# A change to a kernel

A Trainium2 kernel in raw Bass. Each change is traced through the code before it is run; then its result is given, and at the end why.

## The inputs

From the reference program:

~~~python
D_MODEL = 2048
BATCH = 1
SEQ = 256
DEPTH = 1
EPS = 1e-6
HEAD_DIM = 128
GLA_HEADS = 4
GLA_DK = 64
GLA_DV = 128
GLA_GATE_RANK = 16
GLA_TAU = 16.0
GLA_CHUNK = 64
DIL_HEADS = 12
DIL_PATTERNS = ((128, 1), (512, 4), (2048, 16))
ROPE_THETA = 500000.0
ROPE_DIM = HEAD_DIM // 4
MASK_VALUE = -1e30
PEER_HEADS = 8
PEER_NKEYS = 128
PEER_NEXPERTS = PEER_NKEYS * PEER_NKEYS
PEER_QDIM = 256
PEER_TOPK = 16
PEER_TOKEN_BLOCK = 128
GLA_QK_W = GLA_HEADS * GLA_DK
GLA_V_W = GLA_HEADS * GLA_DV
DIL_W = DIL_HEADS * HEAD_DIM
MIX_W = GLA_V_W + DIL_W
IN_SPLITS = (GLA_QK_W, GLA_QK_W, GLA_V_W, GLA_GATE_RANK, GLA_GATE_RANK, GLA_V_W, DIL_W, DIL_W, DIL_W)
IN_W = sum(IN_SPLITS)
DEPTH_2 = 2
EXPAND = 2
D_INNER = EXPAND * D_MODEL
PLE_DIM = 256
N_MIXERS = 2
POOL_WINDOWS = (2, 4, 8, 16)
N_POOL_GROUPS = len(POOL_WINDOWS)
POOL_GROUP_DIM = D_INNER // N_POOL_GROUPS
LRU_HEADS = 16
LRU_BLOCK = D_INNER // LRU_HEADS
CONV_WIDTH = 4
LRU_C = 8.0
RMS_EPS = 1e-6
def setup_inputs(seed=0):
    out = dict(first_inputs(seed))
    for name, value in second_inputs(seed + 1).items():
        if name != "x":
            out[name + "_2"] = value
    return out
def setup_inputs(seed=0):
    import zlib
    import numpy as np
    out = dict(_drawn_inputs(seed))
    spreads = {}
    factors = {'gla_bias_f': 3.072,
     'gla_bias_b': 2.828,
     'gla_out_g': 10.739,
     'q_norm_g': 6.163,
     'k_norm_g': 5.665,
     'conv_b_2': 3.192,
     'lru_ba_2': 61.381,
     'lru_bx_2': 36.427,
     'g_ple_in_2': 15.799,
     'norm2_g': 9.599,
     'g_post_2': 3.086,
     'pool_b_2': 3.018,
     'pool_scale_2': 4.132,
     'g_ple_out_2': 3.058}
    for name, (base, spread) in spreads.items():
        noise = np.random.default_rng([zlib.crc32(name.encode()), seed]).standard_normal(out[name].shape)
        drawn = base * np.exp(spread * noise) if base else spread * noise
        out[name] = jnp.asarray(drawn.astype(out[name].dtype))
    for name, factor in factors.items():
        out[name] = (out[name] * factor).astype(out[name].dtype)
    return out
~~~

## The kernel

This version passes the check below. Parts that the changes do not touch are left out, as marked.

~~~python
import itertools
import concourse.bass as bass
from concourse import mybir
F32 = mybir.dt.float32
FR = mybir.dt.float32r
U32 = mybir.dt.uint32
F16 = mybir.dt.float16
ALU = mybir.AluOpType
ACT = mybir.ActivationFunctionType
AX = mybir.AxisListType
T = 256
D = 2048
KD = 16
NRAW = 3
NSPL = 3
PARTS = [(0, 72), (72, 56)]
NB = 4
NC = 4
NQ = T // NB
NG = 16
NEG = -3.0e38
GATE_SCALE = 16384.0
VECS = [
# ... lines 24 to 28 left out
VOFF = {}
# ... lines 30 to 33 left out
NVEC = _n
SETS = {"logexp": "natural_log_exp_and_others", "gelu": "gelu_apprx_tanh_and_others",
        "sigmoid": "sigmoid_and_others"}
C_GLA = 0
C_ATT = C_GLA + 13
C_WO = C_ATT + 36
C_Q = C_WO + 16
# ... lines 41 to 44 left out
C_L = [C_U1 + 56]
C_O = [C_L[0] + 80]
C_E = [C_O[0] + 32]
C_G = [C_E[0] + 2]
# ... lines 49 to 52 left out
NCH = C_G[1] + 16
LEAD = [4, 7]
O_END = [[C_O[l] + (LEAD[l] + i if i < LEAD[l] else 2 * i + 1) for i in range(16)] for l in range(2)]
EXTRA = {C_E[0] + 1: 3, C_E[1] + 1: 3, C_WO + 3: 2, C_L[0] + 1: 0, C_G[0] + 1: 0, C_G[0] + 2: 1, C_L[1] + 1: 0, C_L[1] + 3: 1, C_G[1] + 1: 0, C_G[1] + 2: 1}
C_DOWN = [C_D0, C_D1]
C_UP = [C_U0, C_U1]
class Steps:
    def __init__(self, sem, names):
        self.sem, self.names, self.k = sem, list(names), 0
        self.value = {n: i + 1 for i, n in enumerate(self.names)}
        assert len(self.value) == len(self.names)
    def one(self, name):
        assert self.names[self.k] == name, (name, self.names[self.k])
        self.k += 1
        return 1
    def at(self, name):
        return self.value[name]
def build(nc, d, out):
    place = {"at": 640}
    def put(name, shape, dt=F32):
        size = 2 if dt == F16 else 4
        for x in shape[1:]:
            size *= x
        t = nc.alloc_sbuf_tensor_at(name, shape, dt, offset=place["at"])
        place["at"] += (size + 31) // 32 * 32
        assert place["at"] <= 229368, (name, place["at"])
        return t
    def sem(name):
        return nc.alloc_semaphore(name)
    XT = put("XT", [128, KD, T])
    def stream():
        place["at"] += (704 - place["at"]) % 1024
    stream()
    A = put("A", [128, KD, 2, T], FR)
    place["at"] += 64
    RAW = put("RAW", [128, NRAW, 2048])
    WH = put("WH", [128, NSPL, 2048], FR)
    WL = put("WL", [128, NSPL, 2048], FR)
    VEC = put("VEC", [128, NVEC])
    ONES = put("ONES", [128, 128])
    IDENT = put("IDENT", [128, 128])
    SQ = put("SQ", [128, 2, T])
    R = put("R", [128, T])
    TMP = put("TMP", [128, 2, T])
# ... lines 97 to 99 left out
    M = put("M", [128, KD, 2, T], FR)
    MB = put("MB", [128, 2, T])
    GM = put("GM", [128, 2, 128])
    RC = put("RC", [32, 2, T])
    SCM = put("SCM", [128, T])
    UPW = put("UPW", [32, 512])
    GD = put("GD", [32, T])
    gla = [place["at"]]
    GQ = put("GQ", [128, 2, T])
    GK = put("GK", [128, 2, T])
    GV = put("GV", [128, 4, T])
    GR = put("GR", [128, 4, T])
    gla.append(place["at"])
    QKV = put("QKV", [128, 3, 3, T])
    BL = put("BL", [128, 4, 4])
    DC = put("DC", [128, 4, 4])
    gla.append(place["at"])
    VN = put("VN", [128, 4, 2, 128])
    KN = put("KN", [128, 4, 2, 128])
    SS = put("SS", [128, 4, 3, 128])
# ... lines 120 to 125 left out
    SQH = put("SQH", [128, 2 * T], FR)
    SQL = put("SQL", [128, 2 * T], FR)
    ONES_R = M[:, 15, 0, 0:128]
    place["at"] = gla[0]
    place["at"] += (768 - place["at"]) % 1024
    WX_HIGH = put("WX_HIGH", [128, 2048], FR)
# ... lines 132 to 134 left out
    WX_LOW = put("WX_LOW", [128, 2048], FR)
# ... lines 136 to 139 left out
    ACC = put("ACC", [128, T])
    place["at"] = base
    GA = put("GA", [128, 72, T])
    I1H = put("I1H", [128, T], F16)
    GTH = put("GTH", [128, T], F16)
    I2T = put("I2T", [128, T])
    GTT = put("GTT", [128, T])
    IOTA = put("IOTA", [128, 128])
    peer = place["at"]
    TV = put("TV", [128, 2, 16, 16])
    TI = put("TI", [128, 2, 16, 16], U32)
    TF = put("TF", [128, 16, 16])
    BV = put("BV", [128, 8, 16])
    BPI = put("BPI", [128, 128], U32)
    BPX = put("BPX", [128, 2, 128], U32)
    BPF = put("BPF", [128, 2, 128])
    CD = put("CD", [128, 16, 16])
    IX = put("IX", [128, 3, 128])
    ES = SP8[:, 0, 0:16]
    IOTA4 = put("IOTA4", [128, 128, NB], F16)
    IOTAH = put("IOTAH", [128, 128], F16)
    GTL = put("GTL", [128, T], F16)
    RE = put("RE", [128, 2, 128, NB], F16)
    CB = put("CB", [128, 2, 2, NB, 128], F16)
    ROW_H, ROW_L = [None, None], [None, None]
# ... lines 165 to 172 left out
    CO = put("CO", [128, NC, 2, T], FR)
    place["at"] = base
    P = put("P", [128, 2, 2, T], FR)
    PT = put("PT", [128, 2, T])
    Y = put("Y", [128, 32, 2, T], FR)
    late = place["at"]
    DD = put("DD", [128, 8, 2, T], FR)
    ZS = put("ZS", [128, 4, T])
    INV = put("INV", [128, 4, 16])
    UP = put("UP", [128, 3, 16 + T])
    place["at"] = late
    UCS = put("UCS", [128, 2, 4, T])
    ZBS = put("ZBS", [128, 2, 4, T])
    RG = put("RG", [128, 4, T])
    IG = put("IG", [128, 4, T])
    place["at"] = late
    OO = put("OO", [128, 16, T])
    place["at"] = base + 4096 + 2048
    YQ = put("YQ", [128, 32, 2, T])
    WX = []
    for x in range(2):
        place["at"] = base + 4096 + 2048 + 30720 * x + 64
        both = put(f"WX{x}", [128, 2, 2048], FR)
# ... lines 196 to 198 left out
    both = put("WXA", [128, 2, 2048], FR)
    WX.append((both[:, 0, :], both[:, 1, :]))
    place["at"] = base
    UQ = put("UQ", [128, 2, 4 + T])
    place["at"] = base + 4096 + 2048 + 49152
    EE = put("EE", [128, 16, T])
    BANK = [nc.alloc_psum_tensor(f"PS{i}", [128, 512], F32) for i in range(8)]
    QY = GA[:, 40:56, :]
    SK = GA[:, 32:40, :].rearrange("p n t -> p (n t)").rearrange("p (c k) -> p c k", c=16)
    SC = GA[:, 56:72, :].rearrange("p n t -> p (n t)").rearrange("p (a c k) -> p a c k", a=2, c=16)
    BB, LS, E1, E2 = (XT[:, 4 * i:4 * i + 4, :] for i in range(4))
    KS = LS
    XF = XT[:, :, :].rearrange("p k t -> p (k t)")
    ST = XF.rearrange("p (s j t) -> p s j t", s=2, t=NG)
    GRING = [x.rearrange("p (s g j t) -> p s g j t", s=2, g=T // NG, t=NG)
             for x in (XF, GA[:, 56:72, :].rearrange("p n t -> p (n t)"))]
    x_away = nc.dram_tensor("x_away", (128, KD * T), F32).ap()
    gates_away = nc.dram_tensor("gates_away", (128, T // NG, 128, NG), F32).ap()
    SM = TMP[:, :, :].rearrange("p s (a c) -> p s a c", a=2)
    SB = {0: SB0, 2: GA[:, 56:72, :], 4: OO, 6: EE, 8: OO}
    IDENT_H = IDENT[:, :].bitcast(F16)
    def vec(name, i=0, p0=0, p1=128):
        o = VOFF[name] + i
        return VEC[p0:p1, o:o + 1]
    order = []
    win = d["w_in"]
# ... lines 225 to 232 left out
    def down_part(p):
        return [down[j] for j in range(PARTS[p][0], sum(PARTS[p]))]
    def up_part(p):
        return [up[:, j, :] for j in range(PARTS[p][0], sum(PARTS[p]))]
    order += down_part(0) + up_part(0) + down_part(1) + up_part(1)
    w2 = d["w_in_2"]
# ... lines 239 to 261 left out
    s_vec, s_gain = sem("vec_landed"), sem("first_gain_landed")
# ... lines 263 to 280 left out
    s_acc = sem("squares_added")
    s_sum = sem("squares_summed")
    s_r = sem("r_made")
    s_sp8 = [sem("sp8_act"), sem("sp8_dve")]
# ... lines 285 to 292 left out
    bank, need, EV, EVA = {}, {}, {}, {}
    held = {}
    def plan(key, b, by, value):
        bank[key], need[key] = b, held.get(b)
        held[b] = (by, value)
    n_ev = n_eva = 0
    def up_bank(p, q):
        return 4 * (1 - p) + q if q < 4 else 4 * p + (C_UP[p] + q) % 4
    acc0, acc1 = {}, {}
    for m in range(10):
        acc0[m] = acc1[m - 1] if m else 0
        acc1[m] = acc0[m] + (14 if m % 2 else 4)
    def plan_dve(key, b):
        nonlocal n_ev
        n_ev += 1
        EV[key] = n_ev
        plan(key, b, s_ev, n_ev)
# ... lines 310 to 347 left out
    PIECES = {"gate": [(0, 2), (2, 4), (4, 6), (6, 8), (8, 12), (12, 16)],
              "lru": [(0, 1), (1, 2), (2, 4), (4, 8), (8, 12), (12, 16)],
              "last": [(8, 12), (12, 14), (14, 16)]}
    LAST_SCALE = [(0, 2), (2, 4), (4, 8)]
    LAST_BANKS = [bank[C_G[1] + i] for i in range(9, 13)]
    UPD = {("gate", 0): 0, ("lru", 0): 6, ("gate", 1): 12, ("last", 1): 18}
    ENDS = [(12, 16, (i,)) for i in range(4)]
    POOL_ENTRY = [(0, 14, (0, 1)), (14, 16, (0,)), (14, 16, (1,)), (0, 16, (2,)), (0, 8, (3,)), "sums", (8, 16, (3,)),
                  (0, 16, (4,))]
    GATE_ENTRY = [(0, 4, (0,)), (0, 4, (1,)), (4, 8, (0, 1)), (0, 8, (2,)), (8, 12, (0, 1, 2)), (0, 12, (3,))] + ENDS + [
        (0, 5, (4,)), "sums", (5, 16, (4,))]
    LRU_ENTRY = [(0, 12, (0, 1, 2, 3))] + ENDS + [(0, 2, (4,)), "sums", (2, 16, (4,))]
    def two(names):
        return [[(x, h) for h in range(w, 12, 2) for x in names] for w in range(2)]
    ap_n = two(("ss", "vt", "qk", "pt", "pv"))
    aa_n = two(("sq", "sh", "ln", "rs", "vn", "e0", "e1", "pt"))
# ... lines 364 to 367 left out
    AP = [Steps(sem(f"att_pe{w}"), ap_n[w]) for w in range(2)]
    AA = [Steps(sem(f"att_act{w}"), aa_n[w]) for w in range(2)]
    AD = [Steps(sem(f"att_dve{w}"), ad_n[w]) for w in range(2)]
    GP = Steps(sem("gla_pe"), ["up", "vt0", "vt1", "kt0", "kt1"] + [(x, k) for k in range(3) for x in ("sp", "st")]
               + [(x, h) for h in range(4) for x in ("sc0", "sc1", "o", "ss")])
    GS = Steps(sem("gla_act"), ["abs", "exp", "ln", "E1", "E2", "DC", "vn0", "vn1", "kn0", "kn1"]
               + [(x, h) for h in range(4) for x in ("er", "ot", "sq", "ln", "rs")])
    GL = Steps(sem("gla_dve"), ["z", "ls0", "ls", "scan", "bl", "rv", "bb", "ks"]
# ... lines 376 to 379 left out
    TP = Steps(sem("topk_pe"), [("sc", q, a) for q in range(4) for a in range(2)] + [("tr", a) for a in range(2)])
    TS = Steps(sem("topk_act"), [("sc", q, a) for q in range(4) for a in range(2)]
               + [x for a in range(2) for x in (("ex", a), ("ix", a, 0), ("ix", a, 1), ("ix", a, 2), ("ix", a, 3))])
    TD = Steps(sem("topk_dve"), [(s, a, hc) for q in range(4) for a in range(2) for hc in range(4 * q, 4 * q + 4)
# ... lines 384 to 394 left out
    SETTLE = {C_WO + 4, C_Q + 3, C_D0 + 3, gate_at[1] + 2, gate_at[16] + 1, gate_at[33] + 2, gate_at[48] + 1,
              gate_at[63] + 1, C_D0 + 69, C_D1 + 2, C_D1 + 4, C_L[0] + 7, C_L[0] + 9, C_L[0] + 24, C_L[0] + 44, C_L[0] + 64, C_G[0] + 7, C_L[1] + 7,
              C_L[1] + 19, C_L[1] + 37, C_L[1] + 55, C_G[1] + 7}
    s_gelu, s_row, s_col = sem("gelu_made"), sem("row_gates_made"), sem("column_onehots_made")
    s_iotas, s_gtl, s_eq = sem("half_iotas_made"), sem("gates_low_made"), sem("row_onehots_made")
    s_gate, s_gev, s_times = sem("gates_in_psum"), sem("gates_evacuated"), sem("gates_applied")
    s_ch, s_cl = sem("coef_high_made"), sem("coef_low_made")
    n_gelu = {}
    for p in range(2):
        for jj in range(PARTS[p][1]):
            n_gelu[p, jj] = len(n_gelu) + 1
    n_gin, n_in = {}, [0, 0]
    for p in range(2):
        for r in range(PARTS[p][1] // 8):
            n_in[r % 2] += 1
            n_gin[p, r] = n_in[r % 2]
    n_coef, coef_used = {}, {}
    for p in range(2):
        for i in range(PARTS[p][1]):
            n_coef[p, i] = len(n_coef) + 1
            coef_used[n_coef[p, i]] = C_UP[p] + i + 1
    L0 = Steps(sem("pool_dve"), ["up0"]
               + [x for g in range(4) for x in
                  [y for i in range(8) for y in [("s", g, i, k) for k in range(g + 1)]
                   + [(s, g, i) for s in ("df", "fx", "fy", "hi", "lo")]]
                  + [(s, g, i) for i in range(8) for s in ("zm", "hy", "ly")]])
    ENTRY_LEAD = (5, 6, 6, 7)
    POOL_LEAD = (5, 6, 6, 7, 7, 8)
    GATE_LEAD = {i: i + 3 + (i > 12) for i in range(4, 15)}
    s_silu = sem("silu_made")
    RECUR_END = [(0,), (1,), (2, 3), (4,), (5, 6), (7, 8)]
    RECUR_DVE = [(0,), (1,), (2, 3), (4,), (5, 6, 7), (8,)]
    L1 = Steps(sem("lru_dve"), ["u0"] + [(s, g, i) for g in range(8) for j in range(5)
                                         for s, i in (("lo", j - 1), ("c2", j), ("c1", j), ("c0", j)) if 0 <= i < 4])
    LA = Steps(sem("lru_act"), [(s, g, i) for g in range(8) for j in range(5)
                                for s, i in (("c3", j), ("hi", j - 1)) if 0 <= i < 4])
    RD = Steps(sem("recur_dve"), [(x, g) for g in range(8) for x in ("ui", "v", "us", "sc", "zy", "lo")])
    RA = Steps(sem("recur_act"), [(x, g) for g in range(8) for x in ("rg", "ig", "th", "ex", "q", "mx", "sr", "hi")])
    def sp_program(e):
        x4 = d["xt"].rearrange("p (k t) -> p k t", k=KD)
        def piece(i):
            e.dma_start(XT[:, 4 * i:4 * i + 4, :], x4[:, 4 * i:4 * i + 4, :]).then_inc(s_xt[i], 16)
        def put_const(name, dst, src):
            e.dma_start(dst, src).then_inc(s_const[name], 16)
        def constants():
            put_const("ones", ONES[:, :], d["ones"][:, :])
            put_const("gla_up", UPW[:, :], d["gla_up"][:, :])
            put_const("scan", SCM[:, :], d["c_scan"][:, :])
            put_const("ident", IDENT[:, :], d["ident"][:, :])
            put_const("gmask", GM[:, :, :], d["c_gmask"].rearrange("p (a t) -> p a t", a=2))
            put_const("rope", RC[:, :, :], d["c_rope"].rearrange("p (a t) -> p a t", a=2))
            put_const("bias", MB[:, :, :], d["c_bias"].rearrange("p (a t) -> p a t", a=2))
        p2 = d["p_2"].rearrange("p (l k t) -> p l k t", l=2, k=2)
        w = VOFF["norm1_g"]
        e.dma_start(VEC[:, w:w + KD], d["vecs"][:, w:w + KD]).then_inc(s_gain, 16)
        piece(0)
        e.dma_start(RAW[:, 0, 0:1024], order[0][:, 0:1024]).then_inc(s_rawa[0], 16)
        piece(1)
        e.dma_start(RAW[:, 1, 0:1024], order[1][:, 0:1024]).then_inc(s_rawa[1], 16)
        e.dma_start(RAW[:, 0, 1024:2048], order[0][:, 1024:2048]).then_inc(s_raw[0], 16)
        piece(2)
        e.dma_start(RAW[:, 1, 1024:2048], order[1][:, 1024:2048]).then_inc(s_raw[1], 16)
        piece(3)
        for c in range(2, NCH):
            if c == NRAW + 1:
                e.dma_start(VEC[:, KD:NVEC], d["vecs"][:, KD:NVEC]).then_inc(s_vec, 16)
                constants()
            if c >= NRAW:
                e.wait_ge(s_lo, c - NRAW + 1)
            e.dma_start(RAW[:, c % NRAW, :], order[c]).then_inc(s_raw[c % NRAW], 16)
            if c == C_L[0] + 4:
                e.wait_ge(s_used, C_L[0])
                e.dma_start(INV[:, :, :], d["c_inv"].rearrange("p (g t) -> p g t", g=4)).then_inc(s_const["inv"], 16)
                e.dma_start(PT[:, :, :], p2[:, 0]).then_inc(s_pt[0], 16)
            if c == C_L[1] + 4:
                e.wait_ge(s_pl, 1)
                e.dma_start(PT[:, :, :], p2[:, 1]).then_inc(s_pt[1], 16)
        o4 = out.rearrange("p (k t) -> p k t", k=KD)
        for q in range(4):
            if q == 3:
                e.wait_ge(s_upd, UPD["last", 1] + 1)
                e.dma_start(o4[:, 8:12, :], XT[:, 8:12, :]).then_inc(s_out, 16)
            e.wait_ge(s_fx, q + 1)
            e.dma_start(o4[:, 2 * q:2 * q + 2, :], XT[:, 2 * q:2 * q + 2, :]).then_inc(s_out, 16)
        for x in (1, 2):
            k0, k1 = PIECES["last"][x]
            e.wait_ge(s_upd, UPD["last", 1] + x + 1)
            e.dma_start(o4[:, k0:k1, :], XT[:, k0:k1, :]).then_inc(s_out, 16)
        e.wait_ge(s_out, 112)
    def block(e, ps, c, b, x, k, first, last):
        wh, wl = W_HIGH[c][:, b * 128:b * 128 + 128], W_LOW[c][:, b * 128:b * 128 + 128]
        e.matmul(ps, wh, x[:, k, 0, :], start=first, stop=False, skip_group_check=True)
        e.matmul(ps, wh, x[:, k, 1, :], start=False, stop=False, skip_group_check=True)
        return e.matmul(ps, wl, x[:, k, 0, :], start=False, stop=last, skip_group_check=True)
    def psum(key):
        return BANK[bank[key]][:, 0:T]
    def wait_bank(e, key):
        if need[key]:
            e.wait_ge(*need[key])
    def settle(e, b):
        e.matmul(BANK[b][:, T:T + 32], IDENT_H[:, 0:128], IDENT_H[:, 128:160], start=True, stop=True,
                 skip_group_check=True)
    def tile(e, c, x):
        wait_bank(e, c)
        e.wait_ge(s_lo, c + 1)
        if c in SETTLE:
            settle(e, bank[c])
        for b in range(16):
            ins = block(e, psum(c), c, b, x, b, b == 0, b == 15)
            if b == 15:
                ins.then_inc(s_used, 1)
            yield b
    def summed(e, m):
        if m == 0:
            e.wait_ge(s_const["ones"], 16)
        else:
            e.wait_ge(s_r, 2 * m - 1)
        if m in (4, 8):
            e.wait_ge(s_eva, EVA[m // 4 - 1, 1, 3])
        if m == 2:
            e.wait_ge(s_ev, EV["up", 1, [up_bank(1, q) for q in range(8)].index(4)])
        e.wait_ge(s_acc, acc1[m])
        if m % 2:
            e.matmul(BANK[4][:, 0:T], ONES[:, :], ACC[:, :], start=True, stop=False)
            e.wait_ge(s_sq, 16 * m + 16)
            e.matmul(BANK[4][:, 0:T], ONES[:, :], SQ[:, 1, :], start=False, stop=True).then_inc(s_sum, 1)
        else:
            for i in range(2):
                ins = e.matmul(BANK[4][:, 0:T], ONES[:, :], SB[m][:, i, :], start=(i == 0), stop=(i == 1))
            ins.then_inc(s_sum, 1)
    def entering(e, m, N, c0, steps):
        ready = -1
        for step in steps:
            if step == "sums":
                summed(e, m)
                continue
            k0, k1, tiles = step
            for k in range(k0, k1):
                for i in tiles:
                    if k == 0:
                        wait_bank(e, c0 + i)
                    if (c0, i) == (C_L[1], 3) and k == 0:
                        e.wait_ge(s_half, 1)
                    elif k == (8 if (c0, i) == (C_L[1], 3) else 0):
                        e.wait_ge(s_lo, c0 + i + 1)
                    if k > ready:
                        e.wait_ge(s_al, 16 * N + k + 1)
                        ready = k
                    ins = block(e, psum(c0 + i), c0 + i, k, A, k, k == 0, k == 15)
                    if k == 15:
                        ins.then_inc(s_used, 1)
    def gla_pe(e, s):
        if s == 0:
            e.wait_ge(s_r, 2)
            e.wait_ge(s_ev, EV[C_GLA])
            e.wait_ge(s_const["gla_up"], 16)
            for n in range(4):
                ins = e.matmul(BANK[3 + n // 2][:, (n % 2) * T:(n % 2) * T + T], UPW[:, n * 128:n * 128 + 128],
                               GD[:, :], start=True, stop=True, skip_group_check=True)
            ins.then_inc(GP.sem, GP.one("up"))
        if s in (7, 8):
            src, nm = ((GV, "vt"), (KS, "kt"))[s - 7]
            if s == 7:
                e.wait_ge(s_const["ident"], 16)
                e.wait_ge(GL.sem, GL.at("z"))
                e.wait_ge(s_ev, EV[C_GLA + 8])
            else:
                e.wait_ge(GL.sem, GL.at(("ks", 3)))
            for hf in range(2):
                if s == 8:
                    e.wait_ge(GS.sem, GS.at(f"vn{hf}"))
                for m in range(2):
                    for tb in range(2):
                        ins = e.transpose(BANK[3 + hf][:, (2 * m + tb) * 128:(2 * m + tb) * 128 + 128],
                                          src[:, 2 * hf + m, tb * 128:tb * 128 + 128], IDENT[:, :])
                ins.then_inc(GP.sem, GP.one(f"{nm}{hf}"))
        if s in (9, 10, 11):
            k = s - 9
            b = BANK[3 + k % 2]
            if k < 2:
                e.wait_ge(GS.sem, GS.at("kn1"))
            else:
                e.wait_ge(GL.sem, GL.at(("st", 0, 3)))
            for n in range(4):
                c = k if n < 2 else 3 - k
                if n == 2:
                    ins.then_inc(GP.sem, GP.one(("sp", k)))
                    e.wait_ge(GP.sem, GP.at(("sp", k)))
                i, tb, p0 = n % 2, c // 2, 64 * (c % 2)
                for hh in range(2):
                    ins = e.matmul(b[64 * hh:64 * hh + 64, n * 128:n * 128 + 128],
                                   KN[p0:p0 + 64, n, tb, 64 * hh:64 * hh + 64], VN[p0:p0 + 64, 2 * i + hh, tb, :],
                                   start=True, stop=True, skip_group_check=True)
            ins.then_inc(GP.sem, GP.one(("st", k)))
        if 12 <= s < 28:
            h, w = (s - 12) // 4, (s - 12) % 4
            i, hp = h // 2, 64 * (h % 2)
            if w == 0:
                if h == 0:
                    e.wait_ge(GL.sem, GL.at(("st", 2, 3)))
                else:
                    e.wait_ge(GS.sem, GS.at(("ln", h - 1)))
                for tb in range(2):
                    for dr in range(2):
                        n = 2 * dr + i
                        ins = e.matmul(BANK[3][:, tb * T + dr * 128:tb * T + dr * 128 + 128],
                                       E2[hp:hp + 64, n, tb * 128:tb * 128 + 128],
                                       E1[hp:hp + 64, n, tb * 128:tb * 128 + 128], start=True, stop=True,
                                       skip_group_check=True)
                    ins.then_inc(GP.sem, GP.one((f"sc{tb}", h)))
            if w == 1:
                bo = BANK[4]
                e.wait_ge(GL.sem, GL.at(("ad1", h)))
                if h:
                    e.wait_ge(GS.sem, GS.at(("sq", h - 1)))
                for tb in range(2):
                    e.matmul(bo[:, tb * 128:tb * 128 + 128], VN[:, h, tb, :], SM[:, tb, 0, :], start=(tb == 0),
                             stop=False, skip_group_check=True)
                for dr in range(2):
                    n = 2 * dr + i
                    for k in range(3):
                        c = k + 1 if dr == 0 else 2 - k
                        ins = e.matmul(bo[:, 64 * c:64 * c + 64], SS[hp:hp + 64, n, k, :],
                                       E1[hp:hp + 64, n, 64 * c:64 * c + 64], start=False, stop=False,
                                       skip_group_check=True)
                ins.then_inc(GP.sem, GP.one(("o", h)))
            if w == 2:
                e.wait_ge(GS.sem, GS.at(("sq", h)))
                e.matmul(BANK[3][:, 0:T], ONES[:, :], BB[:, h, :], start=True, stop=True).then_inc(
                    GP.sem, GP.one(("ss", h)))
    def att_pe(e, x, h):
        w, s = h % 2, h % 3
        if x == "p0":
# ... lines 628 to 630 left out
            else:
                e.wait_ge(s_ones, 1)
            e.matmul(BANK[5][:, :], ONES_R, SQH[:, :], start=True, stop=False)
            e.matmul(BANK[5][:, :], ONES_R, SQL[:, :], start=False, stop=True).then_inc(
                AP[w].sem, AP[w].one(("ss", h)))
            e.wait_ge(s_ev, EV[C_ATT + 3 * h + 2])
# ... lines 637 to 643 left out
        if x == "p2":
            e.wait_ge(AD[w].sem, AD[w].at(("r3", h)))
            e.wait_ge(AA[w].sem, AA[w].at(("vn", h)))
            for qt in range(2):
                ins = e.matmul(BANK[6][:, qt * T:qt * T + T], QKV[:, s, 0, qt * 128:qt * 128 + 128], QKV[:, s, 1, :],
                               start=True, stop=True, skip_group_check=True)
            ins.then_inc(AP[w].sem, AP[w].one(("qk", h)))
        if x == "p3":
# ... lines 652 to 664 left out
    def pe_first(e):
        e.wait_ge(s_zero, 1)
        for i in range(5):
            e.matmul(BANK[4][:, :], SQ[:, 0, 0:128], SQ[:, :, :].rearrange("p a t -> p (a t)"), start=True, stop=True)
        for i, k0, k1 in ((0, 0, 8), (1, 0, 8), (0, 8, 12), (1, 8, 12), (0, 12, 16), (1, 12, 16), (2, 0, 8), (2, 8, 16)):
            if k0 == 0:
# ... lines 671 to 728 left out
    def pe_query(e):
        e.wait_ge(s_al, 16 + 15)
        for c in range(C_Q, C_Q + 16):
            for b in tile(e, c, A):
                if c == C_Q and b == 14:
                    summed(e, 1)
                    e.wait_ge(s_al, 32)
                if c >= C_Q + 4 and (c - C_Q) % 4 < 2 and b == 7:
                    topk_pe(e, (c - C_Q) // 4 - 1, (c - C_Q) % 4)
    def topk_pe(e, q, a):
        if q == 0 and a == 0:
            e.wait_ge(s_const["sub_keys"], 16)
        e.wait_ge(s_ev, EV[C_Q + 4 * q + 3])
        n = 2 * q + a
        if n >= 2:
            e.wait_ge(TS.sem, n - 1)
        for c in range(4):
            hc = 4 * q + c
            ins = e.matmul(BANK[5 + n % 2][:, c * 128:c * 128 + 128], QY[:, hc, a * 128:a * 128 + 128], SK[:, hc, :],
                           start=True, stop=True, skip_group_check=True)
        ins.then_inc(TP.sem, TP.one(("sc", q, a)))
    def topk_index_pe(e, a):
        e.wait_ge(TD.sem, TD.at(("g2", a)))
        e.wait_ge(TS.sem, TS.at(("ix", 0, 3) if a else ("sc", 3, 1)))
        for c in range(3):
            ins = e.transpose(BANK[7][:, c * 128:c * 128 + 128], IX[:, c, :], IDENT[:, :])
        ins.then_inc(TP.sem, TP.one(("tr", a)))
    def gates_pe(e, q):
        n, s, h = q // 2, q // 2 % 2, q % 2
        e.wait_ge(s_row, n + 1)
        e.wait_ge(s_col, n + 1)
        if q >= 2:
            e.wait_ge(s_gev, q - 1)
        for k in range(NB):
            g = BANK[5 + h][:, k * 128:k * 128 + 128]
            e.matmul(g, ROW_H[n >= 8][:, s, h, :, k], CB[:, s, h, k, :], start=True, stop=False, skip_group_check=True)
            ins = e.matmul(g, ROW_L[n >= 8][:, s, h, :, k], CB[:, s, h, k, :], start=False, stop=True,
                           skip_group_check=True)
        ins.then_inc(s_gate, 1)
    def down_pe(e, p):
        for jj in range(PARTS[p][1]):
            c = C_DOWN[p] + jj
            qs = [q for q in range(NQ) if p == 0 and gate_at[q] == c]
            for b in tile(e, c, A):
# ... lines 773 to 780 left out
                if qs and b == (8 if qs[0] < 16 else 9):
                    settle(e, 4)
    def up_pe(e, p):
        n = PARTS[p][1]
# ... lines 785 to 798 left out
    def pe_peer(e):
        down_pe(e, 0)
        up_pe(e, 0)
        down_pe(e, 1)
        up_pe(e, 1)
# ... lines 804 to 820 left out
    def wait_y(e, l, k):
        if l == 0:
            e.wait_ge(L0.sem, L0.at(("ly", k // 8, k % 8)))
        else:
            e.wait_ge(RD.sem, RD.at(("lo", k // 4)))
    def pe_oproj(e, l):
        c0, n = C_O[l], LEAD[l]
        for hf in range(2):
            for i in range(n):
# ... lines 830 to 835 left out
                if hf == 0 and i == 1:
                    settle(e, bank["o", l, i])
                for b in range(16):
                    if i == 0:
# ... lines 840 to 867 left out
    def pe_gate(e, l):
        c0, m = C_G[l], 5 + 4 * l
        entering(e, m - 1, 3 + 2 * l, c0, GATE_ENTRY)
        for c in range(c0 + 5, c0 + 16):
            for _ in tile(e, c, A):
                pass
        if l:
            pe_last(e, m)
        else:
            summed(e, m)
    def pe_last(e, m):
        for q in range(4):
            if q == 1:
                summed(e, m)
            e.wait_ge(s_ev, EV[C_G[1] + 9 + q])
            e.matmul(BANK[LAST_BANKS[q]][:, :], IDENT[:, :], XT[:, 2 * q:2 * q + 2, :].rearrange("p a t -> p (a t)"),
                     start=True, stop=False)
        for q in range(4):
            e.wait_ge(s_em, 6 + (1, 2, 3, 3)[q])
            e.matmul(BANK[LAST_BANKS[q]][:, :], IDENT[:, :], EE[:, 2 * q:2 * q + 2, :].rearrange("p a t -> p (a t)"),
                     start=False, stop=True).then_inc(s_fin, 1)
    def pe_lru(e):
        c0 = C_L[1]
# ... lines 891 to 943 left out
    def first_high(e, c, b):
        e.wait_ge(s_raw[c] if b or c == 2 else s_rawa[c], 16)
        w = slice(1024 * b, 1024 * b + 1024)
        e.activation(W_HIGH[c][:, w], RAW[:, c, w], ACT.Copy).then_inc(s_hi if b else s_hia, 1)
    def hi_to(e, c):
        while at_hi["n"] <= min(c, NCH - 1):
            hi(e, at_hi["n"])
            at_hi["n"] += 1
    def square(e, m, k, src):
        if m % 2:
            if k >= 2:
                e.wait_ge(s_acc, acc0[m] + max(1, k - 2))
            dst = SQ[:, k % 2, :]
        else:
            dst = SB[m][:, k, :]
        e.activation(dst, src, ACT.Square).then_inc(s_sq, 1)
    def a_high(e, N, k, gain):
        if k == 0 and N:
            e.wait_ge(s_used, a_free[N])
        if k == 8 and N in (3, 5):
            e.wait_ge(s_used, C_E[N // 2 - 1] + 2)
        e.activation(A[:, k, 0, :], XT[:, k, :], ACT.Copy, scale=gain).then_inc(s_ah, 1)
    def norm(e, m, loaded=False):
        if not loaded:
            e.preload_act_table_set(SETS["logexp"])
        e.wait_ge(s_sum, m + 1)
        if m in r_last:
            e.wait_ge(*r_last[m])
        if m == 0:
            e.wait_ge(s_vec, 16)
        e.activation(R[:, :], BANK[4][:, 0:T], ACT.Ln, bias=vec("eps"), scale=1.0 / D).then_inc(s_r, 1)
        e.wait_ge(s_r, 2 * m + 1)
        e.activation(R[:, :], R[:, :], ACT.Exp, scale=-0.5).then_inc(s_r, 1)
# ... lines 977 to 1051 left out
    def act_first(e):
# ... lines 1053 to 1069 left out
        e.wait_ge(s_const["ones"], 16)
        e.activation(ONES_R, ONES[:, :], ACT.Copy).then_inc(s_ones, 1)
        for c in range(C_GLA + 3, C_ATT):
            hi_to(e, c + 2)
# ... lines 1074 to 1087 left out
    def act_out(e):
# ... lines 1089 to 1100 left out
        hi_to(e, C_Q + 2)
        norm(e, 1, loaded=True)
    def act_query(e):
        e.wait_ge(s_al, 32)
        e.dma_start(x_away, XF).then_inc(s_xout, 16)
        e.wait_ge(s_used, C_Q)
        e.dma_start(IOTA[:, :], d["c_iota"][:, :]).then_inc(s_const["iota"], 16)
        e.dma_start(SK[:, :, :], d["sub_keys"].rearrange("p (c k) -> p c k", c=16)).then_inc(s_const["sub_keys"], 16)
        for c in range(C_Q, C_Q + 16):
            hi_to(e, c + 2)
            if c >= C_Q + 4 and (c - C_Q) % 4 < 2:
                topk_scores(e, (c - C_Q) // 4 - 1, (c - C_Q) % 4)
    def topk_scores(e, q, a):
        e.wait_ge(TP.sem, TP.at(("sc", q, a)))
        e.activation(SC[:, a, 4 * q:4 * q + 4, :], BANK[5 + a][:, :].rearrange("p (c k) -> p c k", c=4),
                     ACT.Copy).then_inc(TS.sem, TS.one(("sc", q, a)))
    def gates_out(e, q):
        w, s = q % 4, q // 4 % 2
        e.wait_ge(s_gate, q + 1)
        if w == 0 and q >= 8:
            e.wait_ge(s_gout[s], 16 * (q // 8))
        if q == 0:
            e.wait_ge(s_xout, 16)
        e.activation(ST[:, s, :, w * NB:w * NB + NB], BANK[5 + q % 2][:, :].rearrange("p (t j) -> p j t", t=NB),
                     ACT.Copy, scale=1.0 / GATE_SCALE).then_inc(s_gev, 1)
        if w == 3:
            e.wait_ge(s_gev, q + 1)
            e.dma_start(gates_away[:, q // 4, :, :], ST[:, s, :, :]).then_inc(s_gout[s], 16)
    def gates_in(e, p, r):
        p0, n = PARTS[p]
        s, before = r % 2, p0 + 8 * (r - 1)
        if r == 0:
            for x in range(2):
                e.wait_ge(s_gout[x], 16 * (T // NG // 2))
        if r >= 2:
            e.wait_ge(s_times, before)
        e.dma_start(GRING[p][:, s], gates_away[:, :, p0 + 8 * r:p0 + 8 * r + 8, :]).then_inc(s_gin[s], 16)
    def gelu(e, p, jj):
        c = C_DOWN[p] + jj
        e.wait_ge(s_ev, EV[c])
        if p == 0 and jj == 32:
            e.wait_ge(TP.sem, TP.at(("sc", 3, 1)))
        if p == 1:
            e.wait_ge(s_cl, n_coef[0, jj])
        if p == 0 and jj == 56:
            e.wait_ge(TD.sem, TD.at(("g2", 1)))
        e.activation(GA[:, jj, :], TMP[:, n_gelu[p, jj] % 2, :], ACT.Gelu_apprx_tanh).then_inc(s_gelu, 1)
# ... lines 1148 to 1180 left out
    def coef_hi(e, p, i):
        k = n_coef[p, i]
        e.wait_ge(s_times, PARTS[p][0] + i + 1)
        if k > NC:
            e.wait_ge(s_used, coef_used[k - NC])
        e.activation(CO[:, (k - 1) % NC, 0, :], GA[:, i, :], ACT.Copy).then_inc(s_ch, 1)
    def up_act(e, p):
        n = PARTS[p][1]
        for jj in range(n):
            if p == 0 or jj < n - 1:
                hi_to(e, C_UP[p] + jj + (3 if p == 1 and jj == n - 2 else 2))
            if jj + 3 < n:
                coef_hi(e, p, jj + 3)
            if jj % 8 == 4 and 2 <= jj // 8 + 2 < n // 8:
                gates_in(e, p, jj // 8 + 2)
            if p == 0 and jj == n - 4:
                e.wait_ge(s_times, n)
                e.dma_start(XF, x_away).then_inc(s_xback, 16)
    def act_peer(e):
        down_act(e, 0)
        up_act(e, 0)
        down_act(e, 1)
        up_act(e, 1)
    def act_softplus(e):
        lam = VEC[:, VOFF["lru_L_2"]:VOFF["lru_L_2"] + 32]
        e.wait_ge(s_vec, 16)
        e.activation(SP8[:, 1, :], lam, ACT.Abs).then_inc(s_sp8[0], 1)
        e.wait_ge(s_sp8[0], 1)
        e.activation(SP8[:, 0, :], SP8[:, 1, :], ACT.Exp, scale=-1.0).then_inc(s_sp8[0], 1)
        e.wait_ge(s_sp8[1], 1)
        e.activation(SP8[:, 2, :], SP8[:, 1, :], ACT.Ln).then_inc(s_sp8[0], 1)
    def act_pool(e):
# ... lines 1213 to 1224 left out
        act_softplus(e)
        norm(e, 2, loaded=True)
        for g in range(4):
            for x in range(20):
# ... lines 1229 to 1234 left out
    def act_oproj(e, l):
# ... lines 1236 to 1256 left out
        e.preload_act_table_set(SETS["logexp"])
        norm(e, m, loaded=True)
    def e_out(e, l, x):
        e.wait_ge(s_used, C_E[l] + x + 1)
        for q in range(4):
            e.activation(EE[:, 8 * x + 2 * q:8 * x + 2 * q + 2, :],
                         BANK[bank["e", l, x, q]][:, :].rearrange("p (a t) -> p a t", a=2), ACT.Copy).then_inc(s_eva, 1)
    def a_high_piece(e, N, done, k0, k1, gain):
        e.wait_ge(s_upd, done)
        for k in range(k0, k1):
            a_high(e, N, k, vec(gain[0], gain[1] + k))
    def act_ple(e, l):
        c0, N, gain = C_G[l], 3 + 2 * l, ("g_ple_in_2", 16 * l)
        def high(x):
            a_high_piece(e, N, UPD["gate", l] + x + 1, *PIECES["gate"][x], gain)
# ... lines 1272 to 1283 left out
    def act_gate(e, l):
# ... lines 1285 to 1289 left out
        def sig(i):
            e.wait_ge(s_ev, EV[c0 + i])
            e.activation(TMP[:, i % 2, :], TMP[:, i % 2, :], ACT.Sigmoid).then_inc(s_gsig, 1)
        def sqr(i):
            e.wait_ge(s_gm, 16 * l + i + 1)
            square(e, m, i, EE[:, i, :])
        def gain(i):
            e.wait_ge(s_sq, 16 * m + i + 1)
            e.activation(EE[:, i, :], EE[:, i, :], ACT.Copy, scale=vec("g_ple_out_2", 16 * l + i)).then_inc(s_eg, 1)
# ... lines 1299 to 1311 left out
        e.preload_act_table_set(SETS["logexp"])
        norm(e, m, loaded=True)
        gain(13)
        gain(14)
# ... lines 1316 to 1405 left out
    def lo(e, c):
        e.wait_ge(s_hi, c + 1)
        e.tensor_tensor(W_LOW[c], RAW[:, c % NRAW, :], W_HIGH[c].bitcast(F32), ALU.subtract).then_inc(s_lo, 1)
    def first_low(e, c, b):
        e.wait_ge(s_hi if b else s_hia, c + 1)
        w = slice(1024 * b, 1024 * b + 1024)
        e.tensor_tensor(W_LOW[c][:, w], RAW[:, c, w], W_HIGH[c][:, w].bitcast(F32), ALU.subtract).then_inc(
            s_lo if b else s_loa, 1)
    def lo_to(e, c):
        while at_lo["n"] <= min(c, NCH - 1):
            lo(e, at_lo["n"])
            at_lo["n"] += 1
    def lo_half(e, c, b):
        e.wait_ge(s_hi, c + 1)
        w = slice(1024 * b, 1024 * b + 1024)
        e.tensor_tensor(W_LOW[c][:, w], RAW[:, c % NRAW, w], W_HIGH[c][:, w].bitcast(F32), ALU.subtract).then_inc(
            s_lo if b else s_half, 1)
    def a_low(e, N, k, gain):
        e.wait_ge(s_ah, 16 * N + k + 1)
        e.scalar_tensor_tensor(A[:, k, 1, :], XT[:, k, :], gain, A[:, k, 0, :].bitcast(F32), ALU.mult,
                               ALU.subtract).then_inc(s_al, 1)
    def fold(e, m, i):
        S, w = SB[m], 4
        if i < 3:
            e.wait_ge(s_sq, 16 * m + 4 * i + 8)
            rest = S[:, 4 * i + 4:4 * i + 8, :]
        else:
            w, rest = 2, S[:, 2:4, :]
        if i:
            e.wait_ge(s_acc, acc0[m] + i)
        e.tensor_tensor(S[:, 0:w, :], S[:, 0:w, :], rest, ALU.add).then_inc(s_acc, 1)
    def add_square(e, m, k):
        e.wait_ge(s_sq, 16 * m + k + 1)
        if k == 1:
            e.wait_ge(s_sum, m - 1)
            e.tensor_tensor(ACC[:, :], SQ[:, 0, :], SQ[:, 1, :], ALU.add).then_inc(s_acc, 1)
        elif k > 1:
            e.wait_ge(s_acc, acc0[m] + k - 1)
            e.tensor_tensor(ACC[:, :], ACC[:, :], SQ[:, k % 2, :], ALU.add).then_inc(s_acc, 1)
    def gla_dve(e, s):
        B4 = BB[:, :, :].rearrange("p n (c j) -> p n c j", c=4)
# ... lines 1447 to 1537 left out
    def att_dve(e, x, h):
        w, s = h % 2, h % 3
        S, qk = AD[w], QKV[:, s, 0:2, :]
# ... lines 1541 to 1559 left out
        if x == "sm":
# ... lines 1561 to 1565 left out
            e.wait_ge(S.sem, S.at(("sm", h)))
            e.tensor_reduce(A5[:, w, 0], A1[:, w], AX.X, ALU.max, negate=True).then_inc(S.sem, S.one(("mx", h)))
        if x == "rc":
            e.wait_ge(AA[w].sem, AA[w].at(("e1", h)))
# ... lines 1570 to 1580 left out
    def scaled(e, c, dst, m, p1=128):
        e.wait_ge(s_used, c + 1)
        e.wait_ge(s_r, 2 * m + 2)
        e.tensor_tensor(dst, psum(c)[0:p1], R[0:p1, :], ALU.mult).then_inc(s_ev, 1)
    def dve_first(e):
        e.memset(SQ[:, :, :], 0.0).then_inc(s_zero, 1)
        e.wait_ge(s_gain, 16)
        for i in range(4):
# ... lines 1589 to 1650 left out
    def dve_query(e, topk):
        for n in range(16):
            for _ in range(topk_at.count(C_Q + n)):
                next(topk)
            lo_to(e, C_Q + n + 2)
            scaled(e, C_Q + n, QY[:, n, :], 1)
    def topk_dve(e):
        def go(ins, name):
            return ins.then_inc(TD.sem, TD.one(name))
        for q in range(4):
            for a in range(2):
# ... lines 1662 to 1676 left out
        for a in range(2):
            EQ = SC[:, a].rearrange("p c k -> p (c k)").rearrange("p (c k) -> p c k", k=16)
# ... lines 1679 to 1737 left out
    def by_token(x, n):
        return x[:, 8 * n:8 * n + 8].rearrange("p (h t) -> p h t", t=NB).unsqueeze(2).broadcast_to([128, 2, 128, NB])
    def gate_rows(e, n):
        if n == 0:
# ... lines 1742 to 1761 left out
    def column_hot(e, q, k, iota):
        tok = q * NB + k
        return e.tensor_scalar(CB[:, q // 2 % 2, q % 2, k, :], iota[:, :], I2T[:, tok:tok + 1], None, ALU.is_equal)
    def down_dve(e, p, topk=None):
        for jj in range(PARTS[p][1]):
# ... lines 1767 to 1784 left out
    def gate_mult(e, p, i):
        r, s = i // 8, i // 8 % 2
        if i % 8 == 0:
            e.wait_ge(s_gin[s], 16 * n_gin[p, r])
        e.wait_ge(s_gelu, n_gelu[p, i])
        G = GA[:, i, :].rearrange("p (g t) -> p g t", t=NG)
        e.tensor_tensor(G, G, GRING[p][:, s, :, i % 8, :], ALU.mult).then_inc(s_times, 1)
    def coef_lo(e, p, i):
        k = n_coef[p, i]
        e.wait_ge(s_ch, k)
        e.tensor_tensor(CO[:, (k - 1) % NC, 1, :], GA[:, i, :], CO[:, (k - 1) % NC, 0, :].bitcast(F32),
                        ALU.subtract).then_inc(s_cl, 1)
# ... lines 1797 to 1819 left out
    def dve_peer(e, topk):
        down_dve(e, 0, topk)
        assert next(topk, "end") == "end"
        up_dve(e, 0)
        down_dve(e, 1)
        up_dve(e, 1)
    def dve_softplus(e):
        lam = VEC[:, VOFF["lru_L_2"]:VOFF["lru_L_2"] + 32]
        E_, Y_, M_ = SP8[:, 0, :], SP8[:, 1, :], SP8[:, 2, :]
# ... lines 1829 to 1926 left out
        def times_r(x):
            k0, k1 = PIECES["gate"][x]
            e.tensor_tensor(OO[:, k0:k1, :], OO[:, k0:k1, :], R[:, :].unsqueeze(1).broadcast_to([128, k1 - k0, T]),
                            ALU.mult).then_inc(s_om, 1)
        def to_x(x):
            k0, k1 = PIECES["gate"][x]
            e.wait_ge(s_om, 6 * l + x + 1)
            e.tensor_tensor(XT[:, k0:k1, :], XT[:, k0:k1, :], OO[:, k0:k1, :], ALU.add).then_inc(s_upd, 1)
        def lows(x):
            for k in range(*PIECES["gate"][x]):
                a_low(e, 3 + 2 * l, k, vec("g_ple_in_2", 16 * l + k))
# ... lines 1938 to 1951 left out
    def dve_gate(e, l):
        c0, m = C_G[l], 5 + 4 * l
        def mul(i):
            e.wait_ge(s_gsig, 16 * l + i + 1)
            e.tensor_tensor(EE[:, i, :], EE[:, i, :], TMP[:, i % 2, :], ALU.mult).then_inc(s_gm, 1)
# ... lines 1957 to 1975 left out
        e.wait_ge(s_sq, 16 * m + 15)
        e.tensor_tensor(SQ[:, 1, :], EE[:, 15, :], EE[:, 15, :], ALU.mult).then_inc(s_sq, 1)
        if l == 0:
            lo_half(e, c0 + 19, 0)
        e.wait_ge(s_r, 2 * m + 2)
        def lows(x):
            for k in range(*PIECES["lru"][x]):
                a_low(e, 4, k, vec("g_pre_2", 16 + k))
        if l:
            for x, (k0, k1) in enumerate(LAST_SCALE + PIECES["last"]):
# ... lines 1986 to 1988 left out
                if x >= len(LAST_SCALE):
                    e.wait_ge(s_em, 6 + x + 1)
                    e.tensor_tensor(XT[:, k0:k1, :], XT[:, k0:k1, :], EE[:, k0:k1, :], ALU.add).then_inc(s_upd, 1)
            return
        for x, (k0, k1) in enumerate(PIECES["lru"]):
            e.wait_ge(s_eg, 16 * l + k1)
# ... lines 1995 to 2009 left out
    def recur_dve(e, g, x):
        S, UC, ZB = RD, UCS[:, g % 2], ZBS[:, g % 2]
# ... lines 2012 to 2036 left out
    def lru_conv(e, g, i):
        n = 4 * g + i
        UC, U = UCS[:, g % 2, i, :], UQ[:, n % 2, :]
        for k in (2, 1, 0):
            if k == 2:
                e.wait_ge(LA.sem, LA.at(("c3", g, i)))
            else:
                e.wait_ge(L1.sem, L1.at((f"c{k + 1}", g, i)))
            e.scalar_tensor_tensor(UC, U[:, 1 + k:1 + k + T], vec("conv_w_2", 32 * k + n), UC, ALU.mult,
                                   ALU.add).then_inc(L1.sem, L1.one((f"c{k}", g, i)))
    def lru_low(e, g, i):
        n = 4 * g + i
        e.wait_ge(LA.sem, LA.at(("hi", g, i)))
        e.tensor_tensor(Y[:, n, 1, :], UCS[:, g % 2, i, :], Y[:, n, 0, :].bitcast(F32), ALU.subtract).then_inc(
            L1.sem, L1.one(("lo", g, i)))
    def z_mult(e, g, i):
        e.wait_ge(s_zsig, 4 * g + i + 1)
        ZB = ZBS[:, g % 2, i, :]
        e.tensor_tensor(ZB, ZB, TMP[:, i % 2, :], ALU.mult).then_inc(s_zm, 1)
# ... lines 2056 to 2093 left out
    def pool_program(e):
        e.wait_ge(s_const["iota"], 16)
        for n in range(NQ // 2):
            if n >= 2:
                e.wait_ge(s_gate, 2 * n - 2)
            if n % 16 == 0:
                e.wait_ge(TS.sem, TS.at(("ix", n // 16, 1)))
            for h in range(2):
                for k in range(NB if n < 8 else 2):
                    ins = column_hot(e, 2 * n + h, k, IOTA)
            ins.then_inc(s_col, 1)
# ... lines 2105 to 2111 left out
def _panels(np, w, kt=16):
    k, n = w.shape
    a = w.reshape(k // (kt * 128), kt, 128, n // 128, 128).transpose(3, 0, 2, 1, 4)
    return a.reshape(-1, 128, kt * 128)
def _layout(np, x):
    f = np.float32
    o = {}
    def col(v):
        v = np.asarray(v).reshape(-1)
        return v.reshape(-1, 128).T
    def tok(v):
        t, n = v.shape
        return v.T.reshape(n // 128, 128, t).transpose(1, 0, 2)
    cols = {}
    for name, _ in VECS:
# ... lines 2127 to 2179 left out
    o["c_scan"] = np.tile((i % 64 != 0).astype(f), (128, 1))
    o["c_iota"] = np.tile(j.astype(f), (128, 1))
    o["c_inv"] = np.tile(np.concatenate([1.0 / np.minimum(i[:16] + 1, w) for w in (2, 4, 8, 16)]).astype(f), (128, 1))
    return {k: np.ascontiguousarray(v) for k, v in o.items()}
def kernel(**inputs):
    import numpy as np
    import concourse.bacc as bacc
    from concourse.bass_utils import run_bass_kernel_spmd as run
    arrays = _layout(np, {k: np.asarray(v) for k, v in inputs.items()})
    nc = bacc.Bacc("TRN2", target_bir_lowering=False, num_devices=1, dynamic_dma_scratch_size=512)
    d = {k: nc.dram_tensor("in_" + k, a.shape, mybir.dt.from_np(a.dtype), kind="ExternalInput").ap()
         for k, a in arrays.items()}
    out = nc.dram_tensor("out_0", (128, 4096), F32, kind="ExternalOutput").ap()
    build(nc, d, out)
    r = run(nc, [{"in_" + k: a for k, a in arrays.items()}], core_ids=[0])
    y = r.results[0]["out_0"].reshape(128, 16, 256).transpose(2, 1, 0).reshape(1, 256, 2048)
    return np.ascontiguousarray(y)
~~~

## The check

Each version is built for the chip and then run in the instruction-level simulator with its race detector on. The run must end, and the outputs must be finite and agree with the reference within bounds. A version can fail by a data race, a semaphore race, a deadlock, NaN or inf, wrong values, a read of memory that it has not written, or a refusal by the build. The simulator fills memory that was never written with NaN and refuses most reads of bytes that still belong to an earlier tile.

## Change 1, to the kernel above

~~~diff
--- before.py
+++ after.py
@@ -518,10 +518,12 @@
             e.matmul(BANK[4][:, 0:T], ONES[:, :], ACC[:, :], start=True, stop=False)
             e.wait_ge(s_sq, 16 * m + 16)
             e.matmul(BANK[4][:, 0:T], ONES[:, :], SQ[:, 1, :], start=False, stop=True).then_inc(s_sum, 1)
+            settle(e, 4)
         else:
             for i in range(2):
                 ins = e.matmul(BANK[4][:, 0:T], ONES[:, :], SB[m][:, i, :], start=(i == 0), stop=(i == 1))
             ins.then_inc(s_sum, 1)
+            settle(e, 4)
     def entering(e, m, N, c0, steps):
         ready = -1
         for step in steps:
~~~

### Trace

1. The diff has two hunks, both in `summed`.
   - Odd `m`: after the second `ONES` matmul, which increments `s_sum`, `settle(e, 4)` is added.
   - Even `m`: after `ins.then_inc(s_sum, 1)`, the same call is added.
   - Each call issues one matmul that reads `IDENT_H[:, 0:128]` and `IDENT_H[:, 128:160]`. It writes `BANK[4][:, T:T+32]` with `start=True, stop=True`. It adds no wait and no increment.

2. Operands. `IDENT` is [128, 128] fp32, or 256 fp16 values per partition, so columns 128:160 exist. Both inputs are SBUF fp16. The output is columns 256 to 287 of a 512-column fp32 bank, on 128 partitions. The shape is legal for TensorE, and no SBUF space changes.

3. Does the new `start=True` spoil the sum in columns 0:256? The Trainium skill's PSUM page says that `first_mm` clears written bits over the 2 KiB bank and leaves the data. The sum group has already had its last matmul, and matmuls complete in program order. Columns 0:256 keep their values, so the sum itself closes as safe.

4. Who reads bank 4 after the increment? `norm` runs `e.wait_ge(s_sum, m + 1)` and then `e.activation(R[:, :], BANK[4][:, 0:T], ACT.Ln, ...)`. At m=0 the last `ONES` matmul brings `s_sum` to 1 and releases ScalarE. The settle matmul is behind that increment on the PE queue. At m=2 the value is 3, and at m=9 it is 10, with the same arrangement.

5. Does anything hold the settle until the Ln read is over? That read's completion is `s_r` = 2m+1. The next `summed` has `e.wait_ge(s_r, 2 * m - 1)`, which for m=1 is 1, the Ln of m=0. This protects the next sum but stands before it, whereas the new settle stands directly after the current sum. ScalarE waits only for the earlier matmul's increment. No edge runs either way between the settle write and the Ln read.

6. The bytes differ: columns 256:288 are written and 0:256 are read. The bank and all four quadrants are the same. The PSUM page of the Trainium skill says that a TensorE write and a ScalarE read on one bank and quadrant collide even at disjoint columns. Different bytes therefore do not close this suspicion. It applies to every `m`.

7. Is `IDENT` present at each new read? Its only printed writer is SP's `put_const("ident", IDENT[:, :], d["ident"][:, :])`, inside `constants()` at c=4. The order there is ones, gla_up, scan, ident. At m=0 `summed` waits `e.wait_ge(s_const["ones"], 16)`, which covers only the first of these DMAs. `s_acc` and the squares concern `XT` and `SB[0]`, not `IDENT`.

8. Could an earlier PE wait cover ident? The printed one is in `gla_pe` at s==7: `e.wait_ge(s_const["ident"], 16)`. At s==0 that function waits `s_r` for 2, which needs the m=0 Ln and Exp, and these need the m=0 sum. The m=0 settle thus precedes the s==7 wait. Part of `pe_first` is left out, so a wait there cannot be excluded by sight. The printed ones wait gives no order with the ident DMA, since `constants()` issues that one after ones. The DMA write and the settle read form a second unordered pair. If the bytes have not landed, the read would also be of unwritten memory.

9. The regular settles differ. `tile` calls `wait_bank(e, c)` before `settle(e, bank[c])`, so where `need[c]` is set the planned reader that it names has finished. The earliest member of `SETTLE` is `C_WO + 4`, well after the ident wait.

10. Later uses of bank 4. For m=1 in `pe_query`, `summed` is called inside tile `C_Q` at b==14. The settle clears only bits of bank 4. That tile's bank is assigned in left-out lines, so nothing is concluded from it. PE program order keeps later PE writes behind the settle. No semaphore count changes, so neither deadlock nor a semaphore race appears.

11. Weighing: the bank 4 overlap with ScalarE's Ln is unordered at every `m` and rests on printed lines. The m=0 read of `IDENT` adds a race against the constant DMA, and might surface as an unwritten read if the DMA is late. Wrong values are unlikely because the output columns are scratch. The forecast is a data race, with an unwritten read as the nearest alternative.

Verdict before the run: it fails with a data race (chance of passing: 10 in 100).

### Result

The version failed with a data race.

~~~text
PsumBankConflict: PSUM bank conflict (core 0): Activation READ(PS4) and the earlier PE WRITE(PS4) both use PSUM bank 4, partitions 0-31, and nothing orders them: the earlier instruction is PE instruction #227 and engine Activation is only synchronized with PE instructions through #226.
Prior Instruction I-1820 :  PE Matmult out=[dt.float32@PS4_set+256:[[512, 128], [1, 32]]] in=[dt.float16@IDENT_56_set+128:[[256, 128], [1, 32]], dt.float16@IDENT_56_set:[[256, 128], [1, 128]]] start_tensor_calc=True stop_tensor_calc=True tile_size=(128, 128) tile_position=(0, 0) 
Current Instruction I-32585 : ACT Activation wait:S[vec_landed]>=16 out=[dt.float32@R_58_set:[[256, 128], [1, 256]]] in=[dt.float32@PS4_set:[[512, 128], [1, 256]], dt.float32@VEC_54_set+490:[[492, 128], [1, 1]], 0.00048828125, 0] func=ActivationFunctionType.Ln  update:S[r_made]++1
~~~

## Trying a fix

Step 5 found this fault. PE instruction #227 is the settle write at `PS4` column 256; #226 is the sum's last matmul, whose `s_sum` increment releases the `Ln` read. The increment must move onto the settle. Step 8's unordered `IDENT` read at m=0 also needs a wait.

~~~diff
--- before.py
+++ after.py
@@ -493,6 +493,6 @@
             e.wait_ge(*need[key])
     def settle(e, b):
-        e.matmul(BANK[b][:, T:T + 32], IDENT_H[:, 0:128], IDENT_H[:, 128:160], start=True, stop=True,
-                 skip_group_check=True)
+        return e.matmul(BANK[b][:, T:T + 32], IDENT_H[:, 0:128], IDENT_H[:, 128:160], start=True, stop=True,
+                        skip_group_check=True)
     def tile(e, c, x):
         wait_bank(e, c)
@@ -508,4 +508,5 @@
         if m == 0:
             e.wait_ge(s_const["ones"], 16)
+            e.wait_ge(s_const["ident"], 16)
         else:
             e.wait_ge(s_r, 2 * m - 1)
@@ -518,11 +519,10 @@
             e.matmul(BANK[4][:, 0:T], ONES[:, :], ACC[:, :], start=True, stop=False)
             e.wait_ge(s_sq, 16 * m + 16)
-            e.matmul(BANK[4][:, 0:T], ONES[:, :], SQ[:, 1, :], start=False, stop=True).then_inc(s_sum, 1)
-            settle(e, 4)
+            e.matmul(BANK[4][:, 0:T], ONES[:, :], SQ[:, 1, :], start=False, stop=True)
+            settle(e, 4).then_inc(s_sum, 1)
         else:
             for i in range(2):
-                ins = e.matmul(BANK[4][:, 0:T], ONES[:, :], SB[m][:, i, :], start=(i == 0), stop=(i == 1))
-            ins.then_inc(s_sum, 1)
-            settle(e, 4)
+                e.matmul(BANK[4][:, 0:T], ONES[:, :], SB[m][:, i, :], start=(i == 0), stop=(i == 1))
+            settle(e, 4).then_inc(s_sum, 1)
     def entering(e, m, N, c0, steps):
         ready = -1
~~~

`s_sum` still rises by one per sum, now after both the sum and the settle, so every `Ln` read follows both PE writes. The new m=0 wait depends on the ident DMA, which SP issues in the same `constants()` call as ones, so it should close no cycle. The settle clears bits only after the sum is complete. The remaining risk is a live use of bank 4 columns 256:288 in lines left out. Chance of passing: 90 in 100.

The patched version passed the check.

The run confirms the patch, though not on a chip. It cures the fault: the signal now stands on the last PE write to bank 4. It gives up the `Ln` read starting before the settle. "also needs a wait" is too firm: it rests on the printed waits, with part of `pe_first` left out. The failing run's message names no `IDENT` conflict, so the need of the ident wait is unproven.

## Why change 1 failed

The rule, from the message and the PSUM page of the Trainium skill, is that two engines on one bank and quadrant must be ordered, even when their columns are disjoint. Before the change, the sum matmul with the increment was the last PE write to bank 4 in `summed`.

A chip could be harmed too: the PSUM page records `PSUM_COLLISION`, status 1004 and mostly wrong read data when the accesses overlap in time. The chip case was not run.

The trace in hindsight. The forecast was right. Steps 4 to 6 decided it, and at m=0 the message bears them out. For other `m`, "No edge runs either way" in step 5, "It applies to every `m`" in step 6 and "rests on printed lines" in step 11 are too firm: `norm` may also run `e.wait_ge(*r_last[m])`, and the entries of `r_last` are left out. Steps 8 and 11 overstate another point. Step 8 calls the constant DMA's write and the settle's read "a second unordered pair", and step 11 says the m=0 read of `IDENT` "adds a race". The code shows only that the printed waits give no order, with part of `pe_first` left out, as step 8 itself notes. The patched version waits for that DMA at m=0, which orders the read whatever the left-out lines hold; its pass does not show that the wait was missing. Step 1 miscounts: the diff has one hunk with two added lines, not two hunks.

To carry over. When a PE instruction is added after the matmul that signals a PSUM bank's reader, check whether it writes the same bank and quadrant. If so, that write and the read must be ordered, whatever columns the write touches: put the signal on the last such write, or make the added write wait until the read is done.
